# A change to a kernel

A Trainium2 kernel in raw Bass. Each change is traced through the code before it is run; then its result is given, and at the end why.

## The inputs

From the reference program:

~~~python
D_MODEL = 1024
BATCH = 1
SEQ = 512
DEPTH = 1
HEAD_DIM = 64
N_ATTN_HEADS = 8
ATTN_WIDTH = N_ATTN_HEADS * HEAD_DIM
N_SGU_GROUPS = 8
SGU_GROUP_DIM = 64
SGU_WIDTH = N_SGU_GROUPS * SGU_GROUP_DIM
MIX_WIDTH = ATTN_WIDTH + SGU_WIDTH
IN_WIDTH = 3 * ATTN_WIDTH + 2 * SGU_WIDTH
DILATION_PATTERNS = ((128, 1), (512, 4), (2048, 16))
SGU_CHUNK = 128
ROPE_THETA = 500000.0
ROT_DIM = HEAD_DIM // 4
N_GROUPS = 4
EXPERTS_PER_GROUP = 8
TOP_K = 2
EXPERT_FF = 256
LN_EPS = 1e-5
NEG_INF = -1e30
DEEPNORM_ALPHA = (2 * DEPTH) ** 0.25
DEEPNORM_BETA = (8 * DEPTH) ** -0.25
DEPTH_2 = 2
GRID_W = 64
CTX_LEN = 256
N_EVEN = (DEPTH_2 + 1) // 2
N_ODD = DEPTH_2 // 2
EPS = 1e-6
ROPE_BASE = 10000.0
CHUNK = 128
Q_BLOCK = 128
RET_HEADS = 8
RET_DK = 64
RET_DV = 64
RET_WIDTH = RET_HEADS * RET_DV
SSD_HEADS = 8
SSD_HEADDIM = 64
SSD_INNER = SSD_HEADS * SSD_HEADDIM
SSD_GROUPS = 2
SSD_STATE = 128
SSD_CONV = 5
CONV_CH = SSD_INNER + 2 * SSD_GROUPS * SSD_STATE
MLA_HEADS = 16
def setup_inputs(seed=0):
    out = dict(first_inputs(seed))
    for name, value in second_inputs(seed + 1).items():
        if name != "x":
            out[name + "_2"] = value
    return out
def setup_inputs(seed=0):
    import zlib
    import numpy as np
    out = dict(_drawn_inputs(seed))
    spreads = {}
    factors = {'sgu_ln_b': 7.937,
     'b_group': 8.0,
     'b_expert': 8.0,
     'ssd_conv_b_2': 6.224,
     'ssd_d_2': 8.0,
     'ssd_norm_w_2': 8.0,
     'ret_gn_w_2': 8.0,
     'mla_q_norm_w_2': 8.0,
     'mla_kv_norm_w_2': 8.0,
     'final_norm_w_2': 2.79}
    for name, (base, spread) in spreads.items():
        noise = np.random.default_rng([zlib.crc32(name.encode()), seed]).standard_normal(out[name].shape)
        drawn = base * np.exp(spread * noise) if base else spread * noise
        out[name] = jnp.asarray(drawn.astype(out[name].dtype))
    for name, factor in factors.items():
        out[name] = (out[name] * factor).astype(out[name].dtype)
    return out
~~~

## The kernel

This version passes the check below. Parts that the changes do not touch are left out, as marked.

~~~python
import numpy as np
import concourse.bass as bass
from concourse import mybir
P = 128
F32 = mybir.dt.float32
F32R = mybir.dt.float32r
I32 = mybir.dt.int32
U32 = mybir.dt.uint32
NTILE = 24
ALU = mybir.AluOpType
ACT = mybir.ActivationFunctionType
AX = mybir.AxisListType.X
S_, D = 512, 1024
# ... lines 14 to 16 left out
CONST = [("ident", 128), ("ones", 128), ("U", 128), ("L", 128), ("SL", 128), ("dm", 128),
         ("jp1", 1), ("rj", 1), ("invf", 8), ("rank4", 4), ("rank8", 8), ("iot", 128), ("tid", 4),
         ("cosR", 128), ("sinR", 128), ("cosM", 64), ("sinM", 64)]
def constants():
    i = np.arange(P)
    le = (i[:, None] <= i[None, :]).astype(np.float32)
    def axial(rot):
        n = rot // 4
        inv = np.float32(10000.0) ** (-np.arange(n, dtype=np.float32) / np.float32(n))
        row = np.repeat(np.arange(S_ // 64), 64).astype(np.float32)
        col = np.tile(np.arange(64), S_ // 64).astype(np.float32)
        ang = np.concatenate([row[:, None] * inv, col[:, None] * inv], -1).astype(np.float32)
# ... lines 29 to 33 left out
    v = dict(ident=np.eye(P), ones=np.ones((P, P)), U=le, L=le.T, SL=(i[:, None] > i[None, :]),
# ... lines 35 to 44 left out
    lnc = lnc.reshape(4, P, S_).transpose(1, 0, 2).reshape(P, 4 * S_)
    return np.ascontiguousarray(pack), np.ascontiguousarray(lnc)
FOLLOWS = dict(
    score2=("score", 32), o2=("o", 4), p2_T=("prob_T", 32), qk6_T=("qk_T", 16), qk2_T=("qk6_T", 12), kv_s=("kv_r", 6),
# ... lines 49 to 55 stand in the diff
    a_high=("x_high", 8), a_high0=("a_high", 8), a_high1=("a_high0", 6),
    gu_silu0=("silu", 24), gu_silu1=("gu_silu0", 44), ac_high0=("rowsA", 24), ac_high1=("ac_high0", 11), qk6_copy=("qkT_copy", 16),
    qk2_act=("qk6_copy", 12), proj6_copy=("act1", 32), uq_copy=("proj6_copy", 18), mixed_T_copy=("mix_T_copy", 4),
    xb_copy=("h1_T_copy", 8), cq_copy=("z_copy", 12), cqb_copy=("cq_copy", 4), ck_copy=("g_silu", 12), kp_copy=("conv_silu", 8),
# ... lines 60 to 64 left out
    ac_low0=("rowsD", 24), ac_low1=("ac_low0", 11), down_mul0=("y_copy0", 24), down_mul1=("down_mul0", 72),
    down_add1=("down_add0", 72), ssd_norm=("vs_norm", 4), cq_norm=("ssd_norm", 6), ck_norm=("cq_norm", 4), qk2_dve=("hid_T_copy", 24),
    pT_dve=("masked", 32), k_rope=("conv", 8), h2=("h1", 4), result=("h2", 4), combined=("logit", 4), selected=("chosen", 1),
    token_ids=("selected", 1), conv_w=("wsp_m", 1), log_a=("conv_w", 1), cums_used=("log_a", 1), neg_cum=("cums_used", 1))
class Lane:
    def __init__(self, e, own):
        self.e, self.own, self.passed, self.raised, self.tally, self.last = e, own, {}, {}, {}, None
    def wait_ge(self, sig, value):
        if value > 0 and sig.base + value > self.passed.get(sig.sem.name, 0):
            self.e.wait_ge(sig.sem, sig.base + value)
            self.passed[sig.sem.name] = sig.base + value
    def settle(self):
        if self.last:
            self.wait_ge(*self.last)
    def up(self, ins, sig):
# ... lines 80 to 83 left out
        return ins.then_inc(sig.sem, 1)
    def tt(self, dst, a, b, op, inc=None):
        return self.up(self.e.tensor_tensor(dst, a, b, op), inc)
# ... lines 87 to 90 left out
    def stt(self, dst, a, s, b, op0, op1, inc=None):
# ... lines 92 to 94 left out
    def recip(self, dst, a, inc=None):
        return self.up(self.e.reciprocal(dst, a), inc)
    def copy(self, dst, src, inc=None):
        return self.up(self.e.tensor_copy(dst, src), inc)
    def fn(self, dst, src, f, inc=None, **kw):
        return self.up(self.e.activation(dst, src, f, **kw), inc)
    def cast(self, dst, src, inc=None):
        return self.up(self.e.copy(dst, src), inc)
    def mul(self, dst, src, by, inc=None):
        return self.up(self.e.mul(dst, src, by), inc)
    def acc(self, out, pairs, inc=None):
        for k, (l, r) in enumerate(pairs):
            ins = self.e.matmul(out, l, r, start=k == 0, stop=k == len(pairs) - 1)
        if inc:
            self.up(ins, inc)
    def each(self, outs, inc=None):
        for o, l, r in outs:
            ins = self.e.matmul(o, l, r, start=True, stop=True)
        if inc:
            self.up(ins, inc)
    def turns(self, pairs, ident, inc):
        for o, i_ in pairs:
            ins = self.e.transpose(o, i_, ident[0:i_.shape[0], 0:i_.shape[0]])
        self.up(ins, inc)
# ... lines 119 to 121 left out
    def tt(self, *a, **k):
        self.lane.settle()
        return self.lane.tt(*a, **k)
# ... lines 125 to 143 left out
    def __init__(self, name, sem, base, before=None):
        self.name, self.sem, self.base, self.before = name, sem, base, before
class Sems:
    def __init__(self, nc, follows):
        self.nc, self.follows, self.had = nc, follows, {}
    def __call__(self, name):
        if name not in self.had:
# ... lines 151 to 154 left out
            else:
                self.had[name] = Signal(name, self.nc.alloc_semaphore(f"s_{name}"), 0)
# ... lines 157 to 159 left out
def three(ws, xs):
    terms = []
    for (wh, wl), (xh, xl) in zip(ws, xs):
        terms += [(wh, xh), (wh, xl), (wl, xh)]
    return terms
def row(ap1d, n):
    return ap1d.rearrange("(a n) -> a n", a=1).to_broadcast([P, n])
def program(nc, A, out):
    S = Sems(nc, FOLLOWS)
    base = (nc.sbuf_base + 31) // 32 * 32
    def at(name, col, cols, dt=F32):
        return nc.alloc_sbuf_tensor_at(name, [P, cols], dt, offset=base + 4 * col)
    PS = nc.alloc_psum_tensor("PS", [P, 4096], F32)
    def bk(i, n=512, at_=0):
        return PS[:, 512 * i + at_:512 * i + at_ + n]
    H, H_r = at("H", 0, 6144), at("Hr", 0, 6144, F32R)
    con, ada = at("con", 6144, 1306), at("ada", 7584, 192)
    gate, sm = at("gate", 7792, 2048), at("sm", 9840, 292)
    ring, rest = at("ring", 10136, 8192), at("rest", 10136, 8192, F32R)
    E0 = 18328
# ... lines 180 to 185 stand in the diff
    atP = [[at(f"at{l}{n}", E0 + o + w * n, w, F32R) for n in range(2)] for l, o, w in ((0, 6144, 6144), (1, 12288, 4096))]
    silP = [at("sil0", E0 + 18432, 2048), at("sil1", E0 + 6144, 2048)]
    hnP = [at("hn0", E0 + 20480, 2048), at("hn1", E0 + 8192, 2048)]
    wHP = [[at(f"wH{l}{j}", E0 + o, 2048, F32R)[:, :] for j, o in enumerate(os_)]
           for l, os_ in ((0, (22528, 24576, 26624)), (1, (10240, 20480, 22528)))]
    MIX1, AT1 = at("MIXb", E0, 6144), at("ATb", E0 + 6144, 6144)
    C, o = {}, 0
    for n, w in CONST:
        C[n] = con[:, o:o + w]
        o += w
    ident, ones, iot = C["ident"], C["ones"], C["iot"]
# ... lines 197 to 203 stand in the diff
    hd = nc.dram_tensor("hd", (S_, D), F32).ap()
    cumd = nc.dram_tensor("cumd", (6, 1024), F32).ap()
    gd = {(l, m): nc.dram_tensor(f"gd{l}{m}", (2, D), F32).ap() for l in range(2) for m in (2, 5)}
    U = []
    def piece(src, freed, hi=None):
        U.append(dict(src=src, k=src.shape[0] // P, n=src.shape[1], freed=freed, hi=hi, hi_free=None, ord=None))
    def pieces512(w, freed):
        for c in range(w.shape[1] // 512):
            for r in range(2):
                piece(w[512 * r:512 * r + 512, 512 * c:512 * c + 512], freed(c))
    hib = [HI[:, 0:2048], HI[:, 2048:4096]]
    def ada_pieces(q):
        ADA.append(len(U))
        for r in range(2):
            piece(A["w_ada_2"][q // 12][512 * r:512 * r + 512, 512 * (q % 12):512 * (q % 12) + 512],
                  (S("ada_row"), q + 1))
    def in_piece(n):
        W_IN.append(len(U))
        u = (4, 5, 6, 7, 0, 1, 2, 3, 8, 9)[n]
        piece(A["w_in"][0][:, 256 * u:256 * u + 256], (S("proj1"), 4 * n + 4), hib[n % 2])
# ... lines 224 to 230 left out
    W_O = len(U)
    pieces512(A["w_out"][0], lambda c: (S("out1"), 4 * c + 4))
    W0 = A["ret_ssd_w_in_2"][0]
    WQK = len(U)
    pieces512(W0[:, 0:512], lambda c: (S("proj6"), 14))
    pieces512(W0[:, 512:1024], lambda c: (S("proj6"), 18))
    DT = len(U)
    piece(W0[:, 3584:3600], (S("dt_w"), 1))
    RET = len(U)
    for n, a in enumerate((1536, 1792, *range(2560, 3584, 256), 2048, 2304)):
        done = (S("gproj"), 6 * n + 6) if n < 2 else (S("conv_in"), 4 * n - 4) if n < 6 else (S("zproj"), 6 * n - 30)
        piece(W0[:, a:a + 256], done, hib[n % 2])
    RWO = len(U)
    pieces512(A["ret_ssd_w_out_2"][0], lambda c: (S("outp0"), 6 * c + 6))
    FFN, STEPS = [0, 0], [[], []]
    W1 = A["mla_w_in_2"][0]
    wuq, wukv = A["mla_w_uq_2"][0], A["mla_w_ukv_2"][0]
    def ffn_pieces(l):
        nt, ns = (6, 2) if l == 0 else (4, 1)
        FFN[l] = len(U)
        n_gu, n_dn = 0, 0
        st = []
        for g in range(11):
            st.append(("gate", [g]))
# ... lines 255 to 260 left out
        for what, gs in st:
            STEPS[l].append((what, gs, len(U)))
            if what == "down":
                n_dn += 2 * nt
            else:
                n_gu += 2 * ns
            for g in gs:
                hi = wHP[l][(len(U) - FFN[l]) % 3]
                if what == "down":
                    piece(A["w_ffn_down_2"][l][256 * g:256 * g + 256, :], (S(f"down{l}"), n_dn), hi)
                else:
                    w = A["w_ffn_gate_2" if what == "gate" else "w_ffn_up_2"][l]
                    piece(w[:, 256 * g:256 * g + 256], (S(f"gu{l}"), n_gu), hi)
    ffn_pieces(0)
    MLA = len(U)
    pieces512(W1[:, 0:512], lambda c: (S("cq_a"), 4))
    piece(W1[:, 512:768], (S("cq_b"), 4))
    piece(W1[:, 768:1024], (S("ckv"), 6))
    piece(W1[:, 1024:1056], (S("kpe"), 2))
    UQ = []
    for hf in range(2):
        UQ.append(len(U))
        for b in range(3):
# ... lines 284 to 290 stand in the diff
        u["slot"], u["turn"] = n % 4, 16 * (n // 4 + 1)
        u["raw"] = ring[:, 2048 * (n % 4):2048 * (n % 4) + u["k"] * u["n"]]
        if u["hi"] is not None:
            n_split += 1
            u["ord"] = n_split
            u["low"] = rest[:, 2048 * (n % 4):2048 * (n % 4) + 2048]
            u["hi_free"] = hi_had.get(id(u["hi"]))
            hi_had[id(u["hi"])] = u["freed"]
    def cut(u, x):
        return x.rearrange("p (k n) -> p k n", k=u["k"])
    def fetch(s, n, *after):
        u = U[n]
        if n >= 4:
            s.wait_ge(*U[n - 4]["freed"])
        for x in after:
            s.wait_ge(*x)
        s.e.dma_start(cut(u, u["raw"]), u["src"].rearrange("(k p) n -> p k n", p=P)).then_inc(S(f"piece{u['slot']}").sem, 16)
    def landed(x, n):
        x.wait_ge(S(f"piece{U[n]['slot']}"), U[n]["turn"])
        return cut(U[n], U[n]["raw"])
    def high(a, n, *after):
        u = U[n]
        landed(a, n)
        if u["hi_free"]:
            a.wait_ge(*u["hi_free"])
        for x in after:
            a.wait_ge(*x)
        a.cast(u["hi"], u["raw"], inc=S("high"))
    def low(v, n):
# ... lines 320 to 325 stand in the diff
    def ask(v):
        v.wait_ge(S("val"), v.raised[S("arg").name])
    def answer(a, dst, src, f, **kw):
        a.wait_ge(S("arg"), a.raised.get(S("val").name, 0) + 1)
        a.fn(dst, src, f, inc=S("val"), **kw)
    def count(x, name):
        return x.raised.get(S(name).name, 0)
    def rope(v, x, heads, width, r0, half, cs, sn, u, w, inc):
# ... lines 334 to 341 left out
        v.tt(xr[:, :, 0, :], uu[:, :, 0, :], ww[:, :, 1, :], ALU.subtract)
        v.tt(xr[:, :, 1, :], uu[:, :, 1, :], ww[:, :, 0, :], ALU.add, inc=inc)
    def ln_dve(v, x, n, g, b, eps, scratch, inc):
# ... lines 345 to 354 left out
        c.ts(x, x, mv[:, 0:1], rs, ALU.subtract, ALU.mult)
        c.tt(x, x, g, ALU.mult)
        c.tt(x, x, b, ALU.add, inc=inc)
# ... lines 358 to 360 left out
    early = [[gate[:, :], AT[:, 4096:6144]], [R[:, 8192:10240], MIX[:, 0:2048]]]
# ... lines 362 to 367 left out
    def ada_weights(p, c):
# ... lines 369 to 371 left out
        return [landed(p, ADA[c - 16] + r) for r in range(2)]
# ... lines 373 to 375 left out
    def ada_pe(p, c):
        if c < 24:
            w, b, q = ada_weights(p, c), ada_bank(c // 12), c % 12
            p.wait_ge(S("bcol"), 1)
            for i in range(2):
                for j in range(4):
                    k = 2 * j + i
                    ins = p.e.matmul(PS[32 * j:32 * j + 32, 512 * b:512 * b + 512], cTv[:, k, 22 - 2 * q:54 - 2 * q], w[k // 4][:, k % 4, :],
                                     start=q == 0 and i == 0, stop=q == 11 and i == 1)
            p.up(ins, S("ada_row"))
        if c in (12, 24):
            p.wait_ge(S("ada_copy"), c // 12)
            p.each([(bk(ada_bank(c // 12 - 1), 24, 24 * b), arow[:, 128 * b:128 * b + 128], sel24[:, 0:24]) for b in range(4)], S("ada_T"))
    def ada_act(a, c):
        if c in (11, 23):
            a.wait_ge(S("ada_row"), c + 1)
            a.wait_ge(S("ada_T"), c // 12)
            a.cast(arow, bk(ada_bank(c // 12)), inc=S("ada_copy"))
    def ada_dve(v, c):
        if c in (12, 24):
            l = c // 12 - 1
            cut4 = lambda x: x.rearrange("p (c b) -> p c b", b=4)
            v.wait_ge(S("ada_T"), l + 1)
# ... lines 399 to 443 left out
        a.fn(cond, cond, ACT.Silu, inc=S("cond"))
# ... lines 445 to 450 left out
    def begin_dve(v):
        v.up(v.e.memset(H[:, 4736:5168], 0.0), None)
        for q in range(8):
# ... lines 454 to 462 left out
            ts_ = slice(128 * j, 128 * j + 128)
# ... lines 464 to 469 left out
    def spatial_sp(s):
# ... lines 471 to 473 left out
        s.e.dma_start(rows[:, 0:512], row(A["sgu_ln_g"][0], 512)).then_inc(S("in1").sem, 16)
        s.e.dma_start(rows[:, 512:1024], row(A["sgu_ln_b"][0], 512)).then_inc(S("in1").sem, 16)
# ... lines 476 to 507 left out
    def proj3(p, n, t, bank, aH_, aL_, inc):
        wh, wl = parts(p, n)
        ts_ = slice(128 * t, 128 * t + 128)
# ... lines 511 to 520 left out
    def proj1_pe(p):
# ... lines 522 to 527 left out
        def spatial(t):
# ... lines 529 to 588 left out
    def proj1_dve(v):
        def gated(t):
            z = tmp[2 + t % 2]
            v.wait_ge(S("spatial"), t + 1)
# ... lines 593 to 633 left out
    def attn1_pe(p):
# ... lines 635 to 640 left out
        for n in range(35):
            if n < 30 and n % 2 == 0:
                scores1(p, n + 2)
            if n >= 3 and units1[n - 3][1] == 3 and units1[n - 3][0] % 2:
# ... lines 645 to 647 left out
                for b in range(4):
                    for e in range(2):
                        h = 2 * hp + e
                        ins = p.e.matmul(PS[64 * e:64 * e + 64, 512 * 5 + 128 * b:512 * 6], vt[:, b, 64 * h:64 * h + 64],
# ... lines 652 to 713 left out
    def out1_sp(s):
        s.wait_ge(S("masked"), 32)
        s.wait_ge(S("spatial"), 4)
        s.wait_ge(S("gated"), 4)
        for j, nm in enumerate(("ln1_g", "ln1_b", "ln2_g", "ln2_b")):
            s.e.dma_start(lnr[:, 1024 * j:1024 * j + 1024], row(A[nm][0], 1024)).then_inc(S("in3").sem, 16)
# ... lines 720 to 722 left out
        s.e.dma_start(br[:, 0:4], row(A["b_group"][0], 4)).then_inc(S("in3").sem, 16)
        s.e.dma_start(br[:, 4:36], row(A["b_expert"][0].rearrange("g e -> (g e)"), 32)).then_inc(S("in3").sem, 16)
    def out1_pe(p):
# ... lines 726 to 743 left out
        for c in range(2):
            w = [landed(p, W_O + 2 * c), landed(p, W_O + 2 * c + 1)]
            for t in range(4):
                g = 4 * c + t
                if g == 2:
                    p.wait_ge(S("ada_add"), 2)
                    p.turns([(PS[0:16, 512 * 7 + 128 * j:512 * 7 + 128 * j + 128], adav[l][:, 8 * m:8 * m + 8, :].rearrange("p c s -> p (c s)"))
                             for j, (l, m) in enumerate(GATES)], ident, S("gate_T"))
# ... lines 752 to 760 left out
    def out1_act(a):
        for k in range(4):
            a.wait_ge(S("mix_T"), k + 1)
            a.cast(mT[:, 4 + k, :], bk((3, 5, 6)[k % 3]), inc=S("mix_T_copy"))
        def copies(t):
            for b in range(2):
                a.wait_ge(S("h1_T"), 2 * t + b + 1)
                a.cast(hT[:, 4 * b:4 * b + 4, 128 * t:128 * t + 128], bk(5 + b).rearrange("p (k t) -> p k t", k=4), inc=S("h1_T_copy"))
        a.wait_ge(S("gate_T"), 1)
        a.cast(grow, PS[0:16, 512 * 7:512 * 8], inc=S("gate_copy"))
# ... lines 771 to 795 left out
    def gates_kept(g):
        g.wait_ge(S("gate_copy"), 1)
        for j, lm in enumerate(GATES):
            for s_ in range(2):
                g.e.dma_start(gd[lm][s_, :].rearrange("(k p) -> k p", p=P),
                              grow[s_:16:2, 128 * j:128 * j + 128]).then_inc(S("gate_kept").sem, 16)
# ... lines 802 to 808 stand in the diff
            g.wait_ge(S("h1"), t + 1)
            g.e.dma_start(h1d[128 * t:128 * t + 128, :], hl[:, t, :]).then_inc(S("h1_kept").sem, 16)
    wgu_all = A["w_gate_up"][0].rearrange("g e (k p) n -> (g e) p k n", p=P)
    wd_all = A["w_down"][0].rearrange("g e (k p) n -> (g e) p k n", p=P)
# ... lines 813 to 827 left out
    def route_pe(p):
        p.wait_ge(S("chosen"), 1)
        tile = lambda q, n: v32(AS)[:, q, :].unsqueeze(1).to_broadcast([P, n, 32])
        p.e.matmul(bk(0, 160), C["U"], AS5, start=True, stop=False)
        for q in range(4):
            ins = p.e.matmul(bk(0, 160).rearrange("p (t n) -> p t n", t=5)[:, q + 1:5, :], ones, tile(q, 4 - q),
                             start=False, stop=q == 3)
        p.up(ins, S("ranks"))
        p.wait_ge(S("selected"), 1)
        p.acc(bk(1, 48), sel, inc=S("row_ids"))
# ... lines 838 to 874 left out
        c.tt(AS, A1, A2, ALU.add, inc=S("chosen"))
# ... lines 876 to 892 left out
        incl, before = pad[1][:, 16:48], pad[1][:, 15:47]
# ... lines 894 to 920 left out
        v.ts(idx, bk(1, 48), 4096.0, None, ALU.add, inc=S("token_ids"))
# ... lines 922 to 925 left out
        c.tt(dd, m2, m1, ALU.subtract, inc=S("arg"))
# ... lines 927 to 1025 left out
    def experts_pe(p):
# ... lines 1027 to 1033 left out
        def up(j, ks):
            n = TILES[j]
            for k in ks:
                for e in range(2):
                    w = expert_slot(n, 2 * (k // 4) + e).rearrange("p (k n) -> p k n", k=4)
                    ins = p.e.matmul(PS[64 * e:64 * e + 64, 512 * (2 + j % 2):512 * (3 + j % 2)],
                                     hgT[j % 2][:, k, 64 * e:64 * e + 64], w[:, k % 4, :], start=k == 0, stop=k == 7)
            p.up(ins, S("up" if ks[-1] == 7 else "up_half"))
        def down(j):
# ... lines 1043 to 1046 left out
            for c in range(2):
                p.wait_ge(S(f"y_copy{c}"), j)
                for f in range(2):
                    for e in range(2):
                        ins = p.e.matmul(PS[64 * e:64 * e + 64, 512 * (5 + c):512 * (6 + c)],
# ... lines 1052 to 1200 left out
    def qkv_pe(p):
# ... lines 1202 to 1239 left out
        for i in range(10, 18):
# ... lines 1241 to 1243 left out
            if i == 14:
                p.wait_ge(S("dt_w"), 1)
                for b, (t0, ln) in ((6, (0, 512)), (7, (512, 256))):
                    for r in range(2):
                        for j in range(4):
                            ins = p.e.matmul(PS[32 * j:32 * j + 32, 512 * b:512 * b + ln], dtw[:, 2 * j + r, :], aT[:, 2 * j + r, t0:t0 + ln],
# ... lines 1250 to 1377 left out
    def q_by(i, e):
        Z, a_ = ((X, 0), (X, 512), (gate, 0), (gate, 1024), (X, 0), (gate, 0))[i]
# ... lines 1380 to 1391 left out
    def qkv_pool(g):
        for t in range(4):
# ... lines 1394 to 1398 left out
            for s_ in range(2):
                g.e.dma_start(cmb[2 * (t % 2) + s_], yd[S_ * s_ + 128 * t:S_ * s_ + 128 * t + 128, :]).then_inc(S(f"gathered{t}").sem, 16)
# ... lines 1401 to 1442 left out
        c.tt(u, x, u, ALU.min, inc=S("arg"))
        ask(v)
        c.ts(w, u, 1.0, None, ALU.add, inc=S("arg"))
# ... lines 1446 to 1490 left out
        a.fn(CUT, CUT, ACT.Exp, inc=S("val"))
# ... lines 1492 to 1500 left out
    RAW_AT, Y_AT = (3, 4), (2, 6)
    after_state = lambda e, n: [s[0:2] for s in STATES].index((e, n)) + 1
    Y_STATE = [{5: 0, 0: 1, 1: 2, 2: 3, 3: 4}, {4: 0, 3: 1, 2: 2, 1: 3, 0: 4}]
    def state(e, n):
        Z, a_ = ((X, 5632), (MIX, 512))[e]
        return Z[:, a_ + 256 * (n % 2):a_ + 256 * (n % 2) + 256].rearrange("p (g d) -> p g d", g=4)
    def blocks(e, n):
        q = after_state(e, n) - 1
        Z, a_ = (MIX, 1536 + 1024 * q) if q < 3 else (ring, 4096 + 512 * (q - 3)) if q < 7 else (ring, 2048 + 512 * (q - 7))
        return Z[:, a_:a_ + 512]
    def ret_pe(p):
        def kv(i):
# ... lines 1513 to 1518 left out
            for g in range(4):
                for j in range(2):
                    h = 2 * g + j
                    ins = p.e.matmul(out[64 * j:64 * j + 64, g, e0:e0 + ne, :], rk[:, t, 64 * h:64 * h + 64],
                                     vw6[i][:, e0:e0 + ne, 64 * h:64 * h + 64], start=True, stop=True)
            p.up(ins, S("kv_r"))
        def raw(i):
            t = YS[i]
            p.wait_ge(S("mixer_r"), i)
            for g in range(4):
                for j in range(2):
                    rs = slice(64 * j, 64 * j + 64)
                    ins = p.e.matmul(bk(RAW_AT[j], 128, 128 * g), rkT[rs, g, 128 * t:128 * t + 128], rqT[rs, g, 128 * t:128 * t + 128],
                                     start=True, stop=True)
            p.up(ins, S("raw_r"))
        def result(i):
# ... lines 1535 to 1543 left out
            for e in ways:
                for g in range(4):
                    ins = p.e.matmul(bk(b, 128, 128 * g), q_by(i, e)[:, g, :], blocks(e, Y_STATE[e][t])[:, 128 * g:128 * g + 128],
# ... lines 1547 to 1564 left out
    def ret_act(a):
# ... lines 1566 to 1569 left out
        def expand(a_, b_):
            for s_ in range(a_, b_):
                e, n, i = STATES[s_]
                a.wait_ge(S("state_r"), s_ + 1)
                a.wait_ge(S("zeros"), 1 if s_ < 3 else 2 if s_ < 7 else 3)
# ... lines 1575 to 1682 left out
    raw = [R[:, 7680 + 776 * j:8456 + 776 * j] for j in range(2)]
# ... lines 1684 to 1692 left out
    crow = X[0:8, 2048:2816]
    cumF = [x.rearrange("p (h i) -> p h i", h=8) for x in (X[:, 1024:2048], R[:, 9856:10880])]
    CSRC = lambda b: sx[b % 2] if b < 4 else (bmT if b < 6 else cmT)[:, b % 2, :]
    def conv_pe(p):
# ... lines 1697 to 1703 left out
        for b in range(8):
# ... lines 1705 to 1715 left out
            if b in (2, 3):
                p.wait_ge(S("crow"), b - 2)
# ... lines 1718 to 1723 left out
        a.fn(ea, alog, ACT.Exp, inc=S("exp_a"))
# ... lines 1725 to 1898 left out
    def ssd_dve(v):
# ... lines 1900 to 1903 left out
        def prep(i):
            t = ORDER[i]
            v.settle()
            for q in (2 * i, 2 * i + 1):
                v.wait_ge(S("shifted"), q + 1)
                v.wait_ge(S("cum_s"), q + 1)
# ... lines 1910 to 1983 left out
        v.tt(y, y, SZ[ON[m]], ALU.mult, inc=S("z_gated"))
    def ssd_pool(g):
# ... lines 1986 to 1994 left out
        for q, (a_, b_) in enumerate(((0, 4), (4, 6))):
            g.wait_ge(S("crow"), q + 1)
            g.e.dma_start(cumd[a_:b_, :].rearrange("c (h i) -> h c i", h=8),
                          crow[:, 128 * a_:128 * b_].rearrange("h (c i) -> h c i", i=P)).then_inc(S("cum_kept").sem, 16)
        def load(i):
            g.wait_ge(S("cum_kept"), 32)
            g.e.dma_start(cumF[i % 2].rearrange("p h i -> p (h i)"), row(cumd[i, :], 1024)).then_inc(S(f"cum_all{i % 2}").sem, 16)
# ... lines 2002 to 2004 left out
        for i in range(6):
# ... lines 2006 to 2012 left out
            g.tt(G2, wide(C["U"]), bc(dt[:, t, 0:8], P), ALU.mult)
# ... lines 2014 to 2017 left out
    def mix_pe(p):
# ... lines 2019 to 2023 left out
        w = landed(p, RWO)
# ... lines 2025 to 2059 left out
    def ffn_views(l):
        v8k = lambda a_: a_[:, :].rearrange("p (k t) -> p k t", k=8)
        sv = silP[l][:, 0:1536].rearrange("p (f t) -> p f t", f=2)
        acv = [[a_[:, :].rearrange("p (f t) -> p f t", f=2) for a_ in acP[l][b]] for b in range(2)]
        return v8k(atP[l][0]), v8k(atP[l][1]), sv, acv
    def ffn_pe(p, l, oT_, first_w, end):
        nt, segs = NTK[l], GU_SEGS[l]
        aH_, aL_, sv, acv = ffn_views(l)
# ... lines 2068 to 2079 stand in the diff
        wh, wl = parts(p, STEPS[l][0][2])
        def first(f, t0, ln, bank, at_, out, low_, inc):
            fs = slice(128 * f, 128 * f + 128)
            p.wait_ge(S(f"gated_out{l}"), out)
            p.wait_ge(S(f"a_low{l}"), low_)
            p.acc(bk(bank, ln, at_), three([(wh[:, k, fs], wl[:, k, fs]) for k in range(8)],
# ... lines 2086 to 2098 left out
        p.wait_ge(S(f"gated_out{l}"), 2 * nt)
        n_dn = 0
        for m_, (what, gs, first) in enumerate(STEPS[l]):
            if m_ == 0:
                continue
            if what != "down":
                g = gs[0]
                wh, wl = parts(p, first)
                for f in range(2):
                    fs = slice(128 * f, 128 * f + 128)
                    for j, (t0, ln) in enumerate(segs):
                        q = ns * f + j
                        if l == 0:
                            b = q
                            p.wait_ge(*((S("gu_mul0"), 4 * g - 3 + q) if what == "gate" else (S("gu_silu0"), 4 * g + 1 + q)))
                        else:
                            b = q if what == "gate" else 2 + q
                            p.wait_ge(S("gu_silu1" if what == "gate" else "gu_mul1"), 2 * g - 1 + q)
                        p.acc(bk(b, ln), three([(wh[:, k, fs], wl[:, k, fs]) for k in range(8)],
                                               [(aH_[:, k, t0:t0 + ln], aL_[:, k, t0:t0 + ln]) for k in range(8)]), inc=S(f"gu{l}"))
            else:
                ws = [parts(p, first + j) for j in range(len(gs))]
                last = m_ == len(STEPS[l]) - 1
                def down(n, n_dn, part, start, stop):
                    t, c = n // 2, n % 2
                    cs, cc = slice(128 * t, 128 * t + 128), slice(512 * c, 512 * c + 512)
                    terms = three([(acv[gs[i] % 2][0][:, f, cs], acv[gs[i] % 2][1][:, f, cs]) for i in part for f in range(2)],
                                  [(ws[i][0][:, f, cc], ws[i][1][:, f, cc]) for i in part for f in range(2)])
                    for i, (a_, b_) in enumerate(terms):
                        ins = p.e.matmul(bk(4 + n_dn % 3), a_, b_, start=start and i == 0, stop=stop and i == len(terms) - 1)
                    if stop:
                        p.up(ins, S(f"down{l}"))
# ... lines 2131 to 2133 left out
                for n in range(n_ahead):
                    p.wait_ge(S(f"down_mul{l}"), n_dn + n - 2)
                    down(n, n_dn + n, (0,), True, False)
                p.wait_ge(S(f"ac_low{l}"), gs[-1] + 1)
                for n in range(2 * nt):
                    p.wait_ge(S(f"down_mul{l}"), n_dn - 2)
                    if n < n_ahead:
                        down(n, n_dn, (1,), False, True)
# ... lines 2142 to 2146 left out
    def ffn_act(a, l, end):
# ... lines 2148 to 2152 left out
        def norm(t):
# ... lines 2154 to 2156 left out
            a.cast(aH_[:, :, 128 * t:128 * t + 128], xs[t % 2], inc=S(f"a_high{l}"))
        base_T = TAILS_BEFORE[l]
        for t in range(nt):
            a.wait_ge(S(f"res_add{l}"), nt + t + 1)
            a.wait_ge(S("normed_T"), 2 * (base_T + t - 1))
            if t == 0:
                high(a, FFN[l], (S(f"outp{l}"), 1))
# ... lines 2164 to 2168 left out
        for m_, (what, gs, first) in enumerate(STEPS[l]):
            if m_ + 1 < len(STEPS[l]):
                for j in range(len(STEPS[l][m_ + 1][1])):
                    high(a, STEPS[l][m_ + 1][2] + j, (S("normed_T"), 2 * (base_T + nt)))
            if what == "gate":
                g = gs[0]
                for f in range(2):
                    for j, (t0, ln) in enumerate(segs):
# ... lines 2177 to 2181 left out
            elif what == "up":
# ... lines 2183 to 2186 left out
                a.cast(acv[g % 2][0][:, :, 0:128 * nt], sv[:, :, 0:128 * nt], inc=S(f"ac_high{l}"))
# ... lines 2188 to 2190 left out
    def ffn_dve(v, l, end):
# ... lines 2192 to 2197 left out
        def norm(t):
            tail_dve(v, 6, xs[t % 2], l, 3, 4, t, (S(f"a_high{l}"), t - 1))
            v.wait_ge(S(f"a_high{l}"), t + 1)
            v.tt(aL_[:, :, 128 * t:128 * t + 128], xs[t % 2], aH_[:, :, 128 * t:128 * t + 128].bitcast(F32), ALU.subtract,
                 inc=S(f"a_low{l}"))
        for c in range(2):
            for t in range(nt):
                g = nt * c + t
                x = ADDX[l][g % 2]
                hv = ht[:, t, 512 * c:512 * c + 512]
                if g == 0:
                    v.wait_ge(S(f"gate{l}2"), 32 if l == 0 else 16)
                    if l == 0:
# ... lines 2211 to 2217 stand in the diff
                    if t == 0:
                        low(v, FFN[l])
                    v.wait_ge(S("normed_T"), 2 * (base_T + t - 1))
# ... lines 2221 to 2224 left out
        n_dn = 0
        for m_, (what, gs, first) in enumerate(STEPS[l]):
            if m_ == 2:
                v.wait_ge(S("normed_T"), 2 * (base_T + nt))
            if m_ + 1 < len(STEPS[l]):
                for j in range(len(STEPS[l][m_ + 1][1])):
                    low(v, STEPS[l][m_ + 1][2] + j)
            if what == "up":
                g = gs[0]
                for f in range(2):
                    for j, (t0, ln) in enumerate(segs):
# ... lines 2236 to 2244 left out
                v.tt(acv[g % 2][1][:, :, 0:128 * nt], sv[:, :, 0:128 * nt], acv[g % 2][0][:, :, 0:128 * nt].bitcast(F32),
                     ALU.subtract, inc=S(f"ac_low{l}"))
            elif what == "down":
                for t in range(nt):
                    for c in range(2):
                        cc = slice(512 * c, 512 * c + 512)
                        x = TMPS[l][n_dn % 2]
# ... lines 2252 to 2258 stand in the diff
                    if m_ == len(STEPS[l]) - 1:
                        end(v, t)
    ADDX = [[X[:, 5120 + 512 * j:5632 + 512 * j] for j in range(2)]] * 2
# ... lines 2262 to 2290 left out
    def query_pe(p, t):
        if t < 4:
            w = [landed(p, MLA), landed(p, MLA + 1)]
# ... lines 2294 to 2307 left out
    def query_act(a, t):
        if t < 4:
            a.wait_ge(S("cq_a"), t + 1)
            a.cast(cq[:, t, 0:512], bk(2 + t % 2), inc=S("cq_copy"))
# ... lines 2312 to 2318 left out
    def latent_pe(p):
        tail_pe(p, hn1[2], 0, 1)
        query_pe(p, 4)
        p.wait_ge(S("down_mul0"), 72)
# ... lines 2323 to 2330 left out
        def turn_k(i):
            t = CK[i]
            p.wait_ge(S("ck_norm"), i + 1)
# ... lines 2334 to 2353 left out
        for b, (t0, ln) in ((2, (0, 512)), (3, (512, 256))):
            for r in range(2):
                for j in range(4):
                    ins = p.e.matmul(PS[32 * j:32 * j + 32, 512 * b:512 * b + ln], w[:, 2 * j + r, :], aT1[:, 2 * j + r, t0:t0 + ln],
# ... lines 2358 to 2364 left out
    def latent_act(a):
# ... lines 2366 to 2371 left out
        for t in range(4):
            a.wait_ge(S("cq_b"), t + 1)
            a.cast(cq[:, t, 512:768], bk(2 + t % 2, 256), inc=S("cqb_copy"))
            head(cq[:, t, :], 768, rr2[:, t:t + 1])
        for i, t in enumerate(CK):
            a.wait_ge(S("ckv"), i + 1)
            a.cast(ck[:, t, :], bk(2 + i % 2, 256), inc=S("ck_copy"))
            head(ck[:, t, :], 256, rr2[:, 4 + t:5 + t])
        for b, (t0, ln) in ((2, (0, 512)), (3, (512, 256))):
            a.wait_ge(S("kpe"), b - 1)
            a.settle()
            a.cast(kps[:, t0:t0 + ln], bk(b, ln), inc=S("kp_raw"))
        a.wait_ge(S("kp_sel"), 1)
        a.cast(kp, bk(4, 192).rearrange("p (t d) -> p t d", t=6), inc=S("kp_copy"))
    def latent_dve(v):
# ... lines 2387 to 2399 left out
        def turned_q(t):
            for h, (k0, m) in enumerate(((0, 4), (4, 2))):
# ... lines 2402 to 2414 left out
        for i, t in enumerate(CK):
            head(ck[:, t, :], 256, rr2[:, 4 + t:5 + t], S("ck_norm"))
# ... lines 2417 to 2421 left out
        for t in range(4):
            v.wait_ge(S("kp_copy"), 1)
            rope(v, kp[:, t, :], 1, 32, 0, 16, cM[:, t, :], sM[:, t, :], uM, vM, S("kp_rope"))
    def latent_pool(g):
        g.wait_ge(S("down0"), 72)
        g.wait_ge(S("ac_low0"), 11)
# ... lines 2428 to 2433 stand in the diff
    vm = AT1[:, 0:3072].rearrange("p (t d) -> p t d", t=6)
    qx = [R[:, 10240:11008], R[:, 11008:11776]]
# ... lines 2436 to 2441 stand in the diff
    def heads_pe(p, hf):
        if hf == 0:
            p.wait_ge(S("kp_copy"), 1)
            p.wait_ge(S("cqT_copy"), 8)
# ... lines 2446 to 2450 left out
        def turn(i):
# ... lines 2452 to 2456 left out
            else:
                p.wait_ge(S("k_nope"), 12 * hf + 2 * t + 2)
                p.wait_ge(S("k_rope"), 6 * hf + t + 1)
# ... lines 2460 to 2464 left out
        ws = [landed(p, UQ[hf] + b) for b in range(3)]
# ... lines 2466 to 2472 left out
        w = landed(p, UQ[hf] + 3)
# ... lines 2474 to 2484 left out
        for n in range(35):
            if n < 32:
                h, t = units2[n]
# ... lines 2488 to 2492 left out
            if n >= 3 and units2[n - 3][1] == 3:
                h = units2[n - 3][0]
# ... lines 2495 to 2497 left out
                for b in range(6):
                    for e in range(2):
                        ins = p.e.matmul(PS[64 * e:64 * e + 64, 512 * 6:512 * 6 + 256], vm[:, b, 64 * h:64 * h + 64],
                                         pTm[b // 3][:, b % 3, 256 * e:256 * e + 256], start=b == 0, stop=b == 5)
                p.up(ins, S("o2"))
# ... lines 2503 to 2509 left out
    def heads_act(a, hf):
        def turned(i):
# ... lines 2512 to 2515 left out
            a.cast(dT[:, 0:4, 128 * t:128 * t + 128], PS[0:96, 512 * 6:512 * 7].rearrange("p (h t) -> p h t", h=4), inc=S("qk2_act"))
# ... lines 2517 to 2525 left out
        for t in range(6):
            xk = qx[t % 2].rearrange("p (h d) -> p h d", h=8)
            a.wait_ge(S("qk2_T"), 20 * hf + 2 * (3 + t - 1))
            for b in range(2):
                g = 2 * t + b
                a.wait_ge(S("ukv"), 12 * hf + g + 1)
                a.cast(xk[:, 4 * b:4 * b + 4, 0:64], bk(3 + g % 3).rearrange("p (h d) -> p h d", h=4)[:, :, 0:64], inc=S("k_nope"))
            turned(3 + t)
        turned(9)
        for n in range(35):
# ... lines 2536 to 2542 left out
            if n >= 3 and units2[n - 3][1] == 3:
                h = units2[n - 3][0]
                r0, hh = 64 * (h % 2), 8 * hf + h
# ... lines 2546 to 2557 stand in the diff
            n = 20 * hf + 2 * i
# ... lines 2559 to 2564 stand in the diff
            if t:
                turned(t - 1)
        v.wait_ge(S("kp_copy"), 1)
        for t in range(6):
# ... lines 2569 to 2575 left out
            v.copy(xk[:, :, 64:96], kp[:, t, :].unsqueeze(1).to_broadcast([P, 8, 32]), inc=S("k_rope"))
            turned(3 + t)
        turned(9)
        for n in range(35):
# ... lines 2580 to 2591 left out
                v.ts(x, x, l, None, ALU.mult, inc=S("prob2"))
            if 2 <= n < 34:
                q = 32 * hf + n - 2
                t = units2[n - 2][1]
# ... lines 2596 to 2602 stand in the diff
        a.fn(PS[:, 512 * (2 * (t % 2)):512 * (2 * (t % 2)) + 1024], ht[:, t, :], ACT.Square, inc=S("square"), accum_out=ss[:, t:t + 1])
        answer(a, ss[:, 6 + t:7 + t], ss[:, 6 + t:7 + t], ACT.Sqrt)
    def last_dve(v, t):
        rstd_dve(v, t)
        v.wait_ge(S("final_w"), 16)
        v.stt(ht[:, t, :], ht[:, t, :], ss[:, 6 + t:7 + t], fw, ALU.mult, ALU.mult, inc=S("result"))
# ... lines 2609 to 2614 stand in the diff
            s.wait_ge(S("result"), t + 1)
            s.e.dma_start(out[0, 128 * t:128 * t + 128, :], ht[:, t, :]).then_inc(S("out").sem, 16)
        s.wait_ge(S("out"), 64)
    def tensor(e):
# ... lines 2619 to 2638 left out
        ffn_pe(p, 1, oT, MWO, nothing)
# ... lines 2640 to 2741 left out
~~~

## The check

Each version is built for the chip and then run in the instruction-level simulator with its race detector on. The run must end, and the outputs must be finite and agree with the reference within bounds. A version can fail by a data race, a semaphore race, a deadlock, NaN or inf, wrong values, a read of memory that it has not written, or a refusal by the build. The simulator fills memory that was never written with NaN and refuses most reads of bytes that still belong to an earlier tile. The race detector takes semaphore waits and drains, with what follows from them, as order. Queue order serves between TensorE's matmuls and transposes, except in the row-tile case below; on another engine it does not order a compute instruction's write after an earlier compute instruction's read, whatever the distance. It also counts as data races, when nothing orders them, two engines on one PSUM bank and 32-partition quadrant, reads included; two matmuls from different row tiles of one tiling mode into one bank and quadrant; and two Pool instructions in which different Q7 cores both read or both write the same 16 partitions, the cores being counted from each operand's start partition. A wait on an engine's compute instruction covers its earlier compute instructions. Most reads of SBUF or PSUM bytes last written under another tensor's name are refused, padding included.

## Change 1, to the kernel above

~~~diff
--- before.py
+++ after.py
@@ -49,7 +49,7 @@
     y_s=("y_r", 6), sc_s=("raw_r", 6), outp0=("out1", 8), outp1=("outp0", 12), gu0=("up", 24),
     gu1=("gu0", 88), down0=("down", 48), down1=("down0", 72), mixed_T=("mix_T", 4), conv_in=("gproj", 12), zproj=("conv_in", 16),
     uq=("cq_b", 4), ukv=("ckv", 6), xb_T=("h1_T", 8), cq_T=("xb_T", 12), ck_T=("wsp_T", 3),
-    cum_s=("spatial", 4), gate_T=("ada_T", 2), crow=("gate_copy", 1), shifted=("crow", 2), cum_all0=("gathered0", 32), cum_all1=("gathered1", 32), in3=("in1", 80),
+    cum_s=("spatial", 4), o_high=("kp_copy", 1), o_low=("ck_norm", 6), gate_T=("ada_T", 2), crow=("gate_copy", 1), shifted=("crow", 2), cum_all0=("gathered0", 32), cum_all1=("gathered1", 32), in3=("in1", 80),
     cum_kept=("gate_kept", 128), gate_copy=("ada_copy", 2), row_ids=("ranks", 1), cums=("row_ids", 1),
     conv_w_T=("cond_T", 1), norm_w_T=("conv_w_T", 1), cq_a=("dt_raw", 2), kpe=("logit_m", 4), rows_T=("x_T", 8), proj6=("proj1", 40),
     exp2=("exp1", 32), o2_copy=("o_copy", 4), pT_act=("prob_T_copy", 32),
@@ -180,6 +180,7 @@
     AT, ATr = at("AT", E0, 6144), at("ATr", E0, 6144, F32R)
     MIX, MIXr = at("MIX", E0 + 6144, 6144), at("MIXr", E0 + 6144, 6144, F32R)
     R, X = at("R", E0 + 12288, 12288), at("X", E0 + 24576, 6144)
+    Xr = at("Xr", E0 + 24576, 6144, F32R)
     HI, HIw = at("HI", E0 + 30720, 4096, F32R), at("HIw", E0 + 30720, 4096)
     acP = [[[at(f"ac{l}{n}{b}", E0 + 256 * nt * (2 * n + b), 256 * nt, F32R) for n in range(2)] for b in range(2)]
            for l, nt in ((0, 6), (1, 4))]
@@ -197,7 +198,8 @@
     hl = H[:, 0:4096].rearrange("p (t d) -> p t d", t=4)
     ht = H[:, :].rearrange("p (t d) -> p t d", t=6)
     ss = sm[:, 280:292]
-    gv = {2: HIw[:, 0:2048].rearrange("p (s d) -> p s d", s=2), 5: gate[:, :].rearrange("p (s d) -> p s d", s=2)}
+    two = lambda x: x.rearrange("p (s d) -> p s d", s=2)
+    gv = [{2: two(HIw[:, 0:2048]), 5: two(gate[:, :])}, {2: two(gate[:, :])[:, 1:2, :], 5: two(gate[:, :])[:, 0:1, :]}]
     adav = [ada[:, 96 * l:96 * l + 96].rearrange("p (c s) -> p c s", s=2) for l in range(2)]
     h1d = nc.dram_tensor("h1d", (S_, D), F32).ap()
     yd = nc.dram_tensor("yd", (2 * S_, D), F32).ap()
@@ -284,7 +286,10 @@
             piece(wuq[:, 768 * hf + 256 * b:768 * hf + 256 * b + 256], (S("uq"), 12 * hf + 12))
         piece(wukv[:, 1024 * hf:1024 * hf + 1024], (S("ukv"), 12 * hf + 12))
     MWO = len(U)
-    pieces512(A["mla_w_out_2"][0], lambda c: (S("outp1"), 4 * c + 4))
+    WOH = [HI[:, 0:2048], H_r[:, 4096:6144], Xr[:, 2048:4096], ATr[:, 4096:6144]]
+    for c in range(2):
+        for r in range(2):
+            piece(A["mla_w_out_2"][0][512 * r:512 * r + 512, 512 * c:512 * c + 512], (S("outp1"), 4 * c + 4), WOH[2 * c + r])
     ffn_pieces(1)
     n_split, hi_had = 0, {}
     for n, u in enumerate(U):
@@ -320,6 +325,14 @@
         u = U[n]
         v.wait_ge(S("high"), u["ord"])
         v.tt(u["low"], u["raw"], u["hi"].bitcast(F32), ALU.subtract, inc=S("low"))
+    def high_part(a, n, q):
+        u, s_ = U[n], slice(512 * q, 512 * q + 512)
+        landed(a, n)
+        a.cast(u["hi"][:, s_], u["raw"][:, s_], inc=S("high") if q == 3 else None)
+    def low_part(v, n, q):
+        u, s_ = U[n], slice(512 * q, 512 * q + 512)
+        v.wait_ge(S("high"), u["ord"])
+        v.tt(u["low"][:, s_], u["raw"][:, s_], u["hi"][:, s_].bitcast(F32), ALU.subtract, inc=S("low") if q == 3 else None)
     def parts(p, n):
         p.wait_ge(S("low"), U[n]["ord"])
         return cut(U[n], U[n]["hi"]), cut(U[n], U[n]["low"])
@@ -802,7 +815,7 @@
     def gates_rows(g, l, m, n):
         g.wait_ge(S("gate_kept"), 128)
         for s_ in range(n):
-            g.e.dma_start(gv[m][:, s_, :], row(gd[l, m][s_, :], D)).then_inc(S(f"gate{l}{m}").sem, 16)
+            g.e.dma_start(gv[l][m][:, s_, :], row(gd[l, m][s_, :], D)).then_inc(S(f"gate{l}{m}").sem, 16)
     def out1_pool(g):
         gates_kept(g)
         for t in range(4):
@@ -2068,12 +2081,23 @@
         ns = len(segs)
         hns = [hnP[l][:, 1024 * j:1024 * j + 1024] for j in range(2)]
         for c in range(2):
-            w = [landed(p, first_w + 2 * c), landed(p, first_w + 2 * c + 1)]
+            if l == 0:
+                w = [landed(p, first_w + 2 * c), landed(p, first_w + 2 * c + 1)]
+            else:
+                w = [parts(p, first_w + 2 * c + r) for r in range(2)]
             for t in range(nt):
                 g = nt * c + t
                 p.wait_ge(S(f"gated_out{l}"), g - 3)
-                for k in range(4 if l == 0 and g < 4 else 0, 8):
-                    ins = p.e.matmul(bk(g % 4), oT_[:, k, 128 * t:128 * t + 128], w[k // 4][:, k % 4, :], start=k == 0, stop=k == 7)
+                ts_ = slice(128 * t, 128 * t + 128)
+                if l == 0:
+                    for k in range(4 if g < 4 else 0, 8):
+                        ins = p.e.matmul(bk(g % 4), oT_[:, k, ts_], w[k // 4][:, k % 4, :], start=k == 0, stop=k == 7)
+                else:
+                    for k in range(8):
+                        p.wait_ge(S("o_low"), k + 1)
+                        for i, (a_, b_) in enumerate(three([(oH(k)[:, ts_], oL[:, k, ts_])],
+                                                           [(w[k // 4][0][:, k % 4, :], w[k // 4][1][:, k % 4, :])])):
+                            ins = p.e.matmul(bk(g % 4), a_, b_, start=k == 0 and i == 0, stop=k == 7 and i == 2)
                 p.up(ins, S(f"outp{l}"))
                 if c and t:
                     tail_pe(p, hns[(t - 1) % 2], 6, 7)
@@ -2211,7 +2235,7 @@
                         v.wait_ge(S("back"), 80)
                 v.wait_ge(S(f"outp{l}"), g + 1)
                 v.settle()
-                v.tt(x, bk(g % 4), gv[2][:, t // 4, 512 * c:512 * c + 512], ALU.mult, inc=S(f"gated_out{l}"))
+                v.tt(x, bk(g % 4), gv[l][2][:, t // 4, 512 * c:512 * c + 512], ALU.mult, inc=S(f"gated_out{l}"))
                 v.settle()
                 v.tt(hv, hv, x, ALU.add, inc=S(f"res_add{l}"))
                 if c:
@@ -2252,7 +2276,7 @@
                         v.wait_ge(S(f"down{l}"), n_dn + 1)
                         v.wait_ge(S(f"gate{l}5"), 32 if l == 0 else 16)
                         v.settle()
-                        v.tt(x, bk(4 + n_dn % 3), gv[5][:, t // 4, cc], ALU.mult, inc=S(f"down_mul{l}"))
+                        v.tt(x, bk(4 + n_dn % 3), gv[l][5][:, t // 4, cc], ALU.mult, inc=S(f"down_mul{l}"))
                         v.settle()
                         v.tt(ht[:, t, cc], ht[:, t, cc], x, ALU.add, inc=S(f"down_add{l}"))
                         n_dn += 1
@@ -2428,6 +2452,7 @@
         g.e.dma_start(nrm[0:6, 0:128], A["mla_q_norm_w_2"][0].rearrange("(k p) -> k p", p=P)).then_inc(S("norm_w").sem, 16)
         g.e.dma_start(nrm[0:2, 128:256], A["mla_kv_norm_w_2"][0].rearrange("(k p) -> k p", p=P)).then_inc(S("norm_w").sem, 16)
         g.wait_ge(S("gated_out0"), 12)
+        g.wait_ge(S("down_mul0"), 72)
         gates_rows(g, 1, 2, 1)
     qTm = R[0:96, 0:4096].rearrange("p (h t) -> p h t", h=8)
     kTm = R[0:96, 4096:10240].rearrange("p (h t) -> p h t", h=8)
@@ -2436,6 +2461,10 @@
     pb = [AT1[:, 3072:3840], AT1[:, 3840:4608], R[:, 10240:11008]]
     pTm = [Z[:, 4608:6144].rearrange("p (b q) -> p b q", b=3) for Z in (AT1, X)]
     oT = MIX1[:, 0:4096].rearrange("p (k t) -> p k t", k=8)
+    oL = ATr[:, 0:4096].rearrange("p (k t) -> p k t", k=8)
+    oHs = [Z.rearrange("p (k t) -> p k t", k=4) for Z in (HI[:, 2048:4096], Xr[:, 0:2048])]
+    oH = lambda k: oHs[k // 4][:, k % 4, :]
+    SPLIT_AT = {12 + m: divmod(m, 4) for m in range(16)}
     SC = 96.0 ** -0.5
     units2 = [(h, t) for h in range(8) for t in range(4)]
     QK2 = [("q", t) for t in range(4)] + [("k", t) for t in range(6)]
@@ -2546,12 +2575,18 @@
                 a.wait_ge(S("o2"), hh + 1)
                 for e in range(2):
                     a.cast(oT[r0:r0 + 64, hh // 2, 256 * e:256 * e + 256], PS[64 * e:64 * e + 64, 512 * 6:512 * 6 + 256], inc=S("o2_copy"))
+                if h % 2:
+                    a.settle()
+                    a.cast(oH(hh // 2), oT[:, hh // 2, :], inc=S("o_high"))
             if 2 <= n < 34:
                 q = 32 * hf + n - 2
                 t = units2[n - 2][1]
                 a.wait_ge(S("p2_T"), 2 * q + 1)
                 a.wait_ge(S("o2"), 8 * hf + units2[n - 2][0])
                 a.cast(pTm[0][:, :, 128 * t:128 * t + 128], bk(4, 384).rearrange("p (b q) -> p b q", b=3), inc=S("pT_act"))
+            if hf and n in SPLIT_AT:
+                a.wait_ge(S("k_rope"), 12)
+                high_part(a, MWO + SPLIT_AT[n][0], SPLIT_AT[n][1])
     def heads_dve(v, hf):
         def turned(i):
             what, t = QK2[i]
@@ -2559,6 +2594,10 @@
             dT = qTm if what == "q" else kTm
             v.wait_ge(S("qk2_T"), n + 2)
             v.copy(dT[:, 4:8, 128 * t:128 * t + 128], PS[0:96, 512 * 7:512 * 8].rearrange("p (h t) -> p h t", h=4), inc=S("qk2_dve"))
+        def rest_of(h):
+            k = 4 * hf + h // 2
+            v.wait_ge(S("o_high"), k + 1)
+            v.tt(oL[:, k, :], oT[:, k, :], oH(k).bitcast(F32), ALU.subtract, inc=S("o_low"))
         for t in range(4):
             v.wait_ge(S("uq_copy"), 12 * hf + 3 * t + 3)
             rope(v, qx[t % 2], 8, 96, 64, 16, cM[:, t, :], sM[:, t, :], uM, vM, S("q_rope"))
@@ -2596,7 +2635,12 @@
                 v.wait_ge(S("p2_T"), 2 * q + 2)
                 v.wait_ge(S("o2"), 8 * hf + units2[n - 2][0])
                 v.copy(pTm[1][:, :, 128 * t:128 * t + 128], bk(5, 384).rearrange("p (b q) -> p b q", b=3), inc=S("pT_dve"))
-    fw = gv[5][:, 1, :]
+            if n >= 4 and n - 4 < 32 and units2[n - 4][1] == 3 and units2[n - 4][0] % 2:
+                rest_of(units2[n - 4][0])
+            if hf and n - 4 in SPLIT_AT:
+                low_part(v, MWO + SPLIT_AT[n - 4][0], SPLIT_AT[n - 4][1])
+        rest_of(7)
+    fw = HIw[:, 0:1024]
     nothing = lambda x, t: None
     def last_act(a, t):
         a.wait_ge(S("down_add1"), DOWN_AT[1][8] + 2 * t + 2)
@@ -2609,6 +2653,7 @@
     def last_pool(g):
         g.wait_ge(S("down_mul0"), 72)
         gates_rows(g, 1, 5, 1)
+        g.wait_ge(S("outp1"), 8)
         g.e.dma_start(fw, row(A["final_norm_w_2"], 1024)).then_inc(S("final_w").sem, 16)
     def last_sp(s):
         for t in range(4):
~~~

### Trace

1. Hunks in order.
 - FOLLOWS: `o_high` continues `kp_copy` after 1; `o_low` continues `ck_norm` after 6.
 - `Xr`: an F32R name over X.
 - `gv`: now per layer; layer 1 uses gate columns 1024:2048 (m=2) and 0:1024 (m=5).
 - MWO pieces: each gets a high buffer from `WOH`.
 - `high_part`, `low_part`: split by quarters of 512 columns.
 - `gates_rows`: indexes `gv[l][m]`.
 - `ffn_pe`: layer 1 output projection becomes three f32r products per k, banks 0 to 3.
 - `ffn_dve`: two reads through `gv[l]`.
 - `latent_pool`: extra wait on `down_mul0` 72.
 - `oL`, `oHs`, `oH`, `SPLIT_AT`: new views and schedule.
 - `heads_act`: `o_high` casts and weight highs.
 - `heads_dve`: `rest_of` and weight lows.
 - `fw`: moves to HIw 0:1024; `last_pool` waits `outp1` 8.

2. Semaphores. `kp_copy` is raised once in `latent_act`, by ACT, and `o_high` is also ACT. `ck_norm` is raised by DVE's `head(..., S("ck_norm"))` once per entry of CK; `k` and `ck` have six tiles, so base 6 fits. Both continuations keep one raiser. The printed FOLLOWS shows no other successor of either name; lines 60 to 64 are left out.

3. Does `oL` destroy `oT`? `MIX1` is at E0 and so is `ATr`, so `oL` 0:4096 lies exactly over `oT`. `rest_of` subtracts element by element in place for one k: it reads under MIXb and writes under ATr. The other reader of `oT[:, k, :]` is the ACT cast to `oH(k)`, covered by `v.wait_ge(S("o_high"), k + 1)`. Later `oT` writes go to other k. PE then reads these bytes under ATr, the name that wrote them. The overlay holds.

4. Does the `oH` cast see both halves? h=0 fills partitions 0:64 and h=1 fills 64:128 of k=0. `if h % 2` then runs `a.settle()`, which waits ACT's last increment, the second `o2_copy`. That also covers the h=0 copies. The cast at h=7 falls at n=3+31=34, inside `range(35)`.

5. DVE trips. `rest_of` fires at n=4+4h+3: n=11, 19, 27 for h=1, 3, 5. h=7 would be n=35, outside the loop, hence the trailing `rest_of(7)`. This gives k=0..3 for hf 0 and 4..7 for hf 1, so `o_low` reaches 8 in k order. At n=11 DVE waits for ACT's n=10 cast, which needs `o2` of h=1. Its last unit is 7, whose `pT_dve` DVE wrote at n=9. No cycle appears in the printed waits.

6. Weight split trips. `SPLIT_AT` maps n=12..27 to pieces 0..3, quarters 0..3. ACT raises `high` at n=15, 19, 23, 27. DVE's `low_part` for piece 0 starts at n=16 and waits the full `ord`, raised at ACT's n=15; piece 3 starts at n=28 and ends at n=31, inside 35. ACT's n=15 transposed-probability copy is for unit 13, behind DVE's n=16. MWO is appended before `ffn_pieces(1)`, so `ord` matches issue order on both engines. Quarter 0's low overwrites the ring only after all four highs are read. The reads use `ring` and the writes use `rest`, per quarter, so names stay right.

7. Landing and reuse. The four pieces before MWO are freed at `uq` 24 or `ukv` 24, which PE reaches before hf 1's attention, so the fetches do not wait on ACT's split. PE no longer calls `landed`, but `parts` waits `low`, which follows `high`, which follows `landed`. The refill waits `outp1` 4c+4, and the loop raises exactly 4 per c.

8. Are the `WOH` bytes free? `high_part` waits `k_rope` 12, DVE's last rope and key copy. ACT itself has passed `ukv` 24 through `k_nope`, so the projection matmuls are over. H columns 4096:6144 are context tiles 4 and 5; layer 1's output projection and FFN touch t<4. `Xr` 0:4096 stays clear of `pTm` at X 4608:6144 and ADDX at 5120:6144. ATr 4096:6144 lies beyond `oT`; layer 0's `acP` there was finished by `down0` 72. Where `cq`, `kp`, `uM` and `vM` lie is in lines left out.

9. Is `oH(0..3)` in HI 2048:4096 safe in hf 0, with no `k_rope` 12 wait? No printed MLA line uses that half; printed users are the earlier `hib` pieces. hf 1's `oH(4..7)` in Xr 0:2048 comes after an hf 1 `o2`, hence after PE's `k_rope` 12 waits. A hidden scratch in HI cannot be excluded or claimed.

10. PE products. `three` yields (oh,wh), (oh,wl), (ol,wh); all operands are F32R, stationary [128,128], moving [128,512], one bank each. Start is only at k=0, i=0 and stop at k=7, i=2. The Trainium skill's PSUM page says the first matmul's flag clears the whole bank's bits and later ones add; one group per bank fits this. The dropped low-by-low term is tiny. `gated_out1` g-3 protects banks 0 to 3 as they come round.

11. Later writers over the operands. Layer 1 `acP` (E0..E0+4096) is written after `gu1`, which PE issues after every `outp1`. `wHP[1]`, `atP[1]`, `silP[1]` and `hnP[1]` lie from E0+6144 up to E0+24576, clear of `WOH`, `oL` and `oH`. While c=1 still runs, `xs` is written by the norms; its address is left out. `silP` is 2048 wide while `sv` needs 1536, which would suit two such buffers, but that is not shown.

12. Gate rows. `gate` is read by layer 0 until `down_mul0` 72, and `latent_pool` now waits exactly that before overwriting 1024:2048. `[:, 1:2, :]` has one row and t//4 is 0. `fw` goes into HIw only after `outp1` 8, the last read of HI 0:2048, and DVE reads it under HIw after `final_w` 16. All printed `gv` uses are converted.

13. Weighing. Printed lines order every new access, and counts and names agree. The riskiest access is the in-place `oL` over `oT`, closed by the `o_high` wait; next is `oH` in HI during hf 0, which rests on unseen placements. The forecast is that the version will pass.

Verdict before the run: it passes the check (chance of passing: 75 in 100).

### Result

The version passed the check. It also gave the right result on a Trainium2 chip.

## Why change 1 passed

A near version read memory that it had not written, or went out of bounds:

~~~text
RuntimeError: Attempt to read data for sbuf tensor ring_55 (id: 12) accessed memory that's potentially conflicting with
  - rest_56 (line 171, 
~~~

From that version to this one:

~~~diff
--- before.py
+++ after.py
@@ -2641,6 +2641,4 @@
                 low_part(v, MWO + SPLIT_AT[n - 4][0], SPLIT_AT[n - 4][1])
         rest_of(7)
-        if hf:
-            low_part(v, MWO + 3, 3)
     fw = HIw[:, 0:1024]
     nothing = lambda x, t: None
~~~

The easiest place to break is the in-place weight split. `u["raw"]` is a view of `ring` and `u["low"]` a view of `rest`, both at column 10136, so each quarter's subtraction destroys its own input and may run only once per fetch.

`SPLIT_AT = {12 + m: divmod(m, 4) for m in range(16)}` with `if hf and n - 4 in SPLIT_AT` gives n = 16 to 31: sixteen distinct (piece, quarter) pairs, all inside `range(35)`. Quarter 3 of `MWO + 3` falls at n = 31, so nothing remains after the loop. The wait on `high` at `u["ord"]` holds quarter 0 until ACT has read all four quarters.

The near version repeats `low_part(v, MWO + 3, 3)` after `rest_of(7)`. The `high` wait is already met, and the slot cannot be refilled before `outp1` 8, so the call reads columns 1536:2048 of that slot as `ring` after they were written as `rest`. The message names exactly that pair, `ring_55` and `rest_56`; it is cut off before any instruction, but this call is the only difference between the two versions. The deciding rule, that most reads of bytes last written under another name are refused, is the check's, and the message reports such a read. On a chip the repeat would subtract the high part twice and raise `low` once too often (not run).

The trace in hindsight. Step 6 decided it: it ran pieces 0 to 3 and quarters 0 to 3, put piece 3 at n=28 to n=31 inside 35, and noted reads through `ring` and writes through `rest`. The near version breaks exactly that once-per-quarter count. One detail of step 12 is false, without harm: `outp1` 8 is not the last read of HI 0:2048, since `WOH[0]` is the piece with c = 0 and r = 0, which PE last reads for `outp1` 4; the wait on 8 covers it. Steps 8, 9 and 11 left open where `cq`, `kp`, `uM`, `vM`, any scratch in HI 2048:4096 and `xs` lie, since those lines are left out; the pass settles that none of them breaks this version in the simulator, and the right chip result agrees. Step 13 ranked the `oL` over `oT` overlay first, while the near run tested the other in-place overlay, `rest` over `ring`.

To carry over. When an in-place split through two names is spread over a loop's trips, list each (piece, quarter) against the loop bounds: one missed needs a trailing call or a schedule that brings it inside the loop, one repeated reads bytes already overwritten under the other name.
